# A change to a kernel

A Trainium2 kernel in raw Bass. Each change is traced through the code before it is run; then its result is given, and at the end why.

## The inputs

From the reference program:

~~~python
D_MODEL = 1024
BATCH = 1
SEQ = 1024
DEPTH = 1
DEC_BATCH = 1
DEC_SEQ = 32
PAST_LEN = 256
CHUNK = 64
N_META = 16
A_HEADS = 8
A_KV_HEADS = 2
A_GROUP = A_HEADS // A_KV_HEADS
A_HEAD_DIM = 64
A_Q = A_HEADS * A_HEAD_DIM
A_KV = A_KV_HEADS * A_HEAD_DIM
IDX_HEADS = 8
IDX_DIM = 64
IDX_Q = IDX_HEADS * IDX_DIM
TOPK_MAX = 256
Q_BLOCK = 128
B_HEADS = 4
B_KEY_DIM = 128
B_VAL_DIM = 128
B_KW = B_HEADS * B_KEY_DIM
B_WIDTH = B_HEADS * B_VAL_DIM
REC_BLOCK = 16
D_FF = 2816
ALPHA = (2.0 * DEPTH) ** 0.25
BETA = (8.0 * DEPTH) ** -0.25
LN_EPS = 1e-5
RMS_EPS = 1e-6
NEG_INF = -1e30
IN_SPLIT = (A_Q, A_KV, A_KV, IDX_Q, IDX_DIM, IDX_HEADS, B_KW, B_KW, B_WIDTH, B_WIDTH, D_MODEL, D_MODEL)
IN_TOTAL = A_Q + 2 * A_KV + IDX_Q + IDX_DIM + IDX_HEADS + 2 * B_KW + 2 * B_WIDTH + 2 * D_MODEL
kernel_name = 'hybrid_dsa_hgrn2_streaming_step'
_drawn_inputs = setup_inputs
def setup_inputs(seed: int = 0) -> dict:
    key = jax.random.key(seed)
    ks = iter(jax.random.split(key, 64))
    def nrm(shape, scale=1.0):
        return jax.random.normal(next(ks), shape, jnp.float32) * scale
    din = D_MODEL ** -0.5
    in_scales = (din, din, din * BETA, din, din, din, din, din, din * BETA, din, din, din)
    w_in = jnp.concatenate([nrm((DEPTH, D_MODEL, n), s) for n, s in zip(IN_SPLIT, in_scales)], axis=-1)
    return {
        'x_prompt': nrm((BATCH, SEQ, D_MODEL)),
        'x_sample': nrm((DEC_BATCH, DEC_SEQ, D_MODEL)),
        'cache_k': nrm((DEPTH, DEC_BATCH, PAST_LEN, A_KV_HEADS, A_HEAD_DIM)),
        'cache_v': nrm((DEPTH, DEC_BATCH, PAST_LEN, A_KV_HEADS, A_HEAD_DIM), BETA),
        'cache_kidx': nrm((DEPTH, DEC_BATCH, PAST_LEN, IDX_DIM)),
        'state_hgrn': nrm((DEPTH, DEC_BATCH, B_HEADS, B_KEY_DIM, B_VAL_DIM), 0.5),
        'meta': nrm((N_META, D_MODEL)),
        'ln1_g': 1.0 + nrm((DEPTH, D_MODEL), 0.02),
        'ln1_b': nrm((DEPTH, D_MODEL), 0.02),
        'ffn1_wg': nrm((DEPTH, D_MODEL, D_FF), din),
        'ffn1_wu': nrm((DEPTH, D_MODEL, D_FF), din),
        'ffn1_wd': nrm((DEPTH, D_FF, D_MODEL), (D_FF ** -0.5) * BETA),
        'w_in': w_in,
        'lb_param': nrm((DEPTH + 1, B_KW), 0.1),
        'g_norm': 1.0 + nrm((DEPTH, B_HEADS, B_VAL_DIM), 0.02),
        'w_a_proj': nrm((DEPTH, A_Q, D_MODEL), (A_Q ** -0.5) * BETA),
        'w_b_proj': nrm((DEPTH, B_WIDTH, D_MODEL), (B_WIDTH ** -0.5) * BETA),
        'w_out': nrm((DEPTH, D_MODEL, D_MODEL), din * BETA),
        'ln2_g': 1.0 + nrm((DEPTH, D_MODEL), 0.02),
        'ln2_b': nrm((DEPTH, D_MODEL), 0.02),
        'ffn2_wg': nrm((DEPTH, D_MODEL, D_FF), din),
        'ffn2_wu': nrm((DEPTH, D_MODEL, D_FF), din),
        'ffn2_wd': nrm((DEPTH, D_FF, D_MODEL), (D_FF ** -0.5) * BETA),
        'ln3_g': 1.0 + nrm((DEPTH, D_MODEL), 0.02),
        'ln3_b': nrm((DEPTH, D_MODEL), 0.02),
    }
def setup_inputs(seed=0):
    import zlib
    import numpy as np
    out = dict(_drawn_inputs(seed))
    spreads = {}
    factors = {'cache_k': 5.162,
     'cache_v': 3.524,
     'cache_kidx': 3.097,
     'state_hgrn': 3.796,
     'g_norm': 33.451,
     'ln2_g': 7.743,
     'ln2_b': 16.633,
     'ln3_g': 22.963,
     'ln3_b': 23.809}
    for name, (base, spread) in spreads.items():
        noise = np.random.default_rng([zlib.crc32(name.encode()), seed]).standard_normal(out[name].shape)
        drawn = base * np.exp(spread * noise) if base else spread * noise
        out[name] = __import__('jax').numpy.asarray(drawn.astype(out[name].dtype))
    for name, factor in factors.items():
        out[name] = (out[name] * factor).astype(out[name].dtype)
    return out
~~~

## The kernel

This version passes the check below. Parts that the changes do not touch are left out, as marked.

~~~python
import itertools
import math
from contextlib import ExitStack
import concourse.bass as bass
from concourse import mybir
F32 = mybir.dt.float32
F32R = mybir.dt.float32r
BF16 = mybir.dt.bfloat16
I32 = mybir.dt.int32
ALU = mybir.AluOpType
ACT = mybir.ActivationFunctionType
AX = mybir.AxisListType
P = 128
D = 1024
KD = D // P
N_META, SEQ, DEC, PAST = 16, 1024, 32, 256
LP = N_META + SEQ
T = LP + DEC
# ... lines 19 to 27 left out
HEADS, DH = 8, 64
QB = 128
NB = SEQ // QB
# ... lines 31 to 33 left out
BH, DK = 4, 128
# ... lines 35 to 52 left out
class Core:
    IDENT, Y, H_HI, H_LO = 0, 512, 34816, 69120
    UP_RAW, UP_HI, UP_LO, DN_RAW, DN_HI, DN_LO = 103424, 119808, 136192, 152576, 160768, 168960
# ... lines 56 to 58 left out
    STAGE, V_TOK, SMALL, K_TOK = 139328, 147904, 204224, 205248
# ... lines 60 to 62 left out
    def sem(self, name):
        self.sems.append(self.nc.alloc_semaphore(name=name))
        return self.sems[-1]
# ... lines 66 to 69 left out
    def at(self, offset, name, shape, dtype=F32):
        return self.nc.alloc_sbuf_tensor_at(name, shape, dtype, offset=BASE + offset)
# ... lines 72 to 78 left out
        at = self.next
# ... lines 80 to 83 left out
    t0, n = TT[tile]
# ... lines 85 to 93 left out
class Load:
# ... lines 95 to 111 left out
    def identity(self, pool):
        ident = self.c.ident
# ... lines 114 to 118 left out
        t0, n = TT[t]
# ... lines 120 to 132 left out
        t0, n = TT[t]
# ... lines 134 to 156 left out
        for dst, part in ((self.gamma, "_g"), (self.beta, "_b")):
# ... lines 158 to 160 left out
        t0, w = CHUNKS[n]
# ... lines 162 to 240 left out
        at = lambda o, n, s, d=F32: c.at(o, f"{name}_{n}", s, d)
        sem = lambda n: c.sem(f"{name}_{n}")
        self.up_raw = at(c.UP_RAW, "up_raw", [P, 2, KD, 2 * P])
        self.up_hi = at(c.UP_HI, "up_hi", [P, 2, 2, KD, P], F32R)
        self.up_lo = at(c.UP_LO, "up_lo", [P, 2, 2, KD, P], F32R)
        self.dn_raw = at(c.DN_RAW, "dn_raw", [P, 2, D])
        self.dn_hi, self.dn_lo = at(c.DN_HI, "dn_hi", [P, 2, D], F32R), at(c.DN_LO, "dn_lo", [P, 2, D], F32R)
# ... lines 248 to 253 left out
        self.up_in, self.dn_in = sem("up_in"), sem("dn_in")
        self.up_hi_done, self.up_lo_done, self.dn_hi_done, self.dn_lo_done = sem("uphi"), sem("uplo"), sem("dnhi"), sem("dnlo")
# ... lines 256 to 315 left out
        t0, w = CHUNKS[n]
# ... lines 317 to 333 left out
        t0, w = CHUNKS[n]
# ... lines 335 to 359 left out
        t0, w = CHUNKS[n]
# ... lines 361 to 374 left out
        t0, w = CHUNKS[n]
# ... lines 376 to 393 left out
def front(c, block, dram, st):
# ... lines 395 to 414 left out
    def _(pe):
# ... lines 416 to 438 left out
        pe.wait_ge(f.dn_lo_done, 1)
# ... lines 440 to 511 left out
class LastNorm:
# ... lines 513 to 551 left out
        t0, n = TT[t]
# ... lines 553 to 575 left out
    def normalise(self, act, t):
# ... lines 577 to 579 left out
        if t < R:
            act.wait_ge(self.f.up_lo_done if t < 2 else self.f.dn_lo_done, 2 * GROUPS if t < 2 else GROUPS)
# ... lines 582 to 618 left out
class QueryStack:
    def __init__(self, c, name, stack, pairs):
        self.stack, self.pairs = stack, pairs
        self.hi_done, self.lo_done, self.crossed = (c.sem(f"{name}_{n}") for n in ("qhi", "qlo", "qx"))
# ... lines 623 to 627 left out
    def heads(self, act, n, tile):
        for here, _, head, cols, q in self.parts(n, tile):
            act.activation(self.stack[here, head, cols], q, ACT.Copy).then_inc(self.hi_done, 1)
    def rests(self, dve, n, tile):
# ... lines 632 to 634 left out
        for i, (_, there, head, cols, q) in enumerate(self.parts(n, tile)):
            dve.wait_ge(self.lo_done, 4 * n + i + 1)
            dve.tensor_copy(self.stack[there, head, cols], q).then_inc(self.crossed, 1)
# ... lines 638 to 640 left out
class Projection:
# ... lines 642 to 656 left out
        self.at = {x: k for k, x in enumerate(order)}
# ... lines 658 to 660 left out
        for col, m, at in self.tiles[n]:
# ... lines 662 to 666 left out
    def split_hi(self, act, n):
# ... lines 668 to 670 left out
        act.activation(self.hi[self.buffer(n)], self.raw[:, n % 2], ACT.Copy).then_inc(self.hi_done, 1)
# ... lines 672 to 676 left out
        t0, w = CHUNKS[i]
# ... lines 678 to 685 left out
    def drain(self, act, n, i, outs, func=ACT.Copy, scale=1.0):
        t0, w = CHUNKS[i]
# ... lines 688 to 693 left out
    at, out = 0, {}
# ... lines 695 to 700 left out
SP = {"aq": 0, "ga": 4, "gb": 12, "bg": 20}
# ... lines 702 to 720 left out
class Decay:
# ... lines 722 to 734 left out
        sem = lambda n: c.sem(f"rc_{n}")
# ... lines 736 to 754 left out
    def decay(self, act, s_mm, scores):
# ... lines 756 to 761 left out
        act.wait_ge(self.sig_done, 1 + BH)
        for h in range(BH):
            act.activation(fx[:, h, :], fx[:, h, :], ACT.Sigmoid).then_inc(self.sig_done, 1)
        act.wait_ge(self.sig_done, 1 + 2 * BH)
        act.activation(self.rest[:], self.lb[:], ACT.Copy, scale=-1.0, bias=1.0).then_inc(self.rest_done, 1)
# ... lines 767 to 771 left out
        h, t0 = self.quarters[n % self.NQ]
# ... lines 773 to 811 left out
        h, t0 = self.quarters[n % self.NQ]
# ... lines 813 to 815 left out
class Recurrence:
# ... lines 817 to 824 left out
        sem = lambda n: c.sem(f"rc_{n}")
# ... lines 826 to 842 left out
        t0, w = self.span(n)
# ... lines 844 to 849 left out
        t0, w = self.span(n)
# ... lines 851 to 855 left out
        t0, w = self.span(n)
# ... lines 857 to 863 left out
        t0, w = self.span(n)
# ... lines 865 to 871 left out
        t0, w = self.span(n)
# ... lines 873 to 887 left out
    def keep_turned(self, act, n, dst, done, turned):
        t0, w = self.span(n)
# ... lines 890 to 893 left out
        act.activation(dst[0:w, n % 2, :], self.ps_kv[0:w, :], ACT.Copy).then_inc(done, 1)
    def sample_state_grown(self, dve):
# ... lines 896 to 898 left out
        dve.tensor_tensor(by_head(self.sample_state[:]), by_head(self.sample_state[:]),
                          self.g[:, :, self.NRT:self.NRT + 1].broadcast_to([P, BH, DK]), ALU.mult).then_inc(self.st_done, 1)
    def mask(self, dve, n):
        t0, w = self.span(n)
# ... lines 903 to 906 left out
        dve.tensor_scalar(dst, self.ps_ao[0:w, 0:BH * w], 1e30, -1e30, ALU.min, ALU.max).then_inc(self.bounded, 1)
        dve.wait_ge(self.bounded, n + 1)
        dve.tensor_tensor(self.by_head(dst), self.by_head(dst),
                          self.causal[0:w, 0:w].unsqueeze(1).broadcast_to([w, BH, w]), ALU.mult).then_inc(self.att_done, 1)
    def add(self, dve, n):
# ... lines 912 to 921 left out
        dve.tensor_tensor(by_head(self.state[:, 1 - n % 2]), by_head(self.grown_state[:]),
                          self.g[:, :, n:n + 1].broadcast_to([P, BH, DK]), ALU.mult).then_inc(self.st_done, 1)
    def keep_out(self, dve, n):
        t0, w = self.span(n)
        dve.wait_ge(self.out_mm, n + 1)
        dve.tensor_copy(self.rq[:, :, t0:t0 + w], self.by_head(self.ps_ao[:, 0:BH * w])).then_inc(self.out_done, 1)
def index_and_project(c, block, dram, st, f, norm):
# ... lines 929 to 941 left out
    sem = lambda n: c.sem(f"ix_{n}")
# ... lines 943 to 973 left out
        sem(n) for n in ("kidx_in", "wi_mm", "wi", "kidx_mm", "ks", "kx"))
# ... lines 975 to 978 left out
    units = []
# ... lines 980 to 989 left out
    blocks = [(n, b, QB) for n, b in enumerate(range(1, NB))] + [(NB - 1, "s", DEC)]
    def scores(b, rows):
        at, keys = SCORE_AT[b]
        return c.score[0:rows, at:at + keys]
    @block.sync
    def _(sp):
# ... lines 996 to 1004 left out
        for n in range(3):
            t0, w = CHUNKS[n]
            sp.wait_ge(norm.shifted, KD * (n + 1))
            sp.dma_start(c.y_spill[:, :, t0:t0 + w], c.y[:, :, t0:t0 + w]).then_inc(h_out[n], 16)
# ... lines 1009 to 1018 left out
        sp.dma_start(dram["new_v_p"][0:N_META, :], c.v_meta[:]).then_inc(tok_out, 16)
        sp.dma_start(dram["new_v_p"][N_META:LP, :].rearrange("(n p) m -> p n m", p=P), c.v_tok[:, 0:SEQ // P, :]).then_inc(tok_out, 16)
# ... lines 1021 to 1024 left out
    def _(pool):
# ... lines 1026 to 1029 left out
        for n in range(4, NTL):
            if n == NI + 2:
                pool.wait_ge(queries.crossed, 16)
                pool.iota(dist[:].bitcast(I32), [[-1, LP]], base=LP - P, channel_multiplier=1).then_inc(dist_set, 1)
            if n == NI + 6:
                pool.wait_ge(s_mm, len(units))
# ... lines 1036 to 1038 left out
    def _(pe):
# ... lines 1040 to 1068 left out
        for t, (t0, n) in enumerate(TT):
# ... lines 1070 to 1072 left out
        pe.wait_ge(queries.crossed, 16)
# ... lines 1074 to 1088 left out
        for what, n in order:
# ... lines 1090 to 1101 left out
    def _(act):
# ... lines 1103 to 1120 left out
        for n in range(NI):
# ... lines 1122 to 1132 left out
            else:
                act.wait_ge(queries.crossed, 4)
                act.activation(k_hi[0:DH], ik, ACT.Copy).then_inc(k_hi_done, 1)
# ... lines 1136 to 1169 left out
        act.wait_ge(queries.crossed, 16)
# ... lines 1171 to 1183 left out
        for what, n in order:
# ... lines 1185 to 1190 left out
            elif what == "K":
                act.wait_ge(dc.scaled, 2 * dc.NQ)
                for g in range(2):
                    act.activation(c.ka_hi[halves[g], g, :], c.ak[halves[g], 0:LP], ACT.Copy).then_inc(ka_hi_done, 1)
# ... lines 1195 to 1197 left out
    def _(dve):
# ... lines 1199 to 1223 left out
        dve.tensor_scalar(wi[:, 1:NB, :], turned[:, 0:NB - 1, 0:HEADS], scale, None, ALU.mult).then_inc(wi_done, 1)
        dve.tensor_scalar(wi[0:DEC, NB, :], turned[0:DEC, NB - 1, 0:HEADS], scale, None, ALU.mult).then_inc(wi_done, 1)
        dve.wait_ge(ki_turned, 1)
        for t, (t0, n) in enumerate(TT):
# ... lines 1228 to 1241 left out
        dve.wait_ge(acc_done, len(units))
# ... lines 1243 to 1288 left out
        with dve.Fori(0, 31) as r:
# ... lines 1290 to 1301 left out
            dve.wait_ge(d, r * per + (at + 1 + len(blocks)))
            dve.tensor_scalar(take[:], cnt[:], TOPK - 0.5, bit_f[:, 0:1], ALU.is_ge, ALU.mult).then_inc(d, 1)
            dve.wait_ge(d, r * per + (at + 2 + len(blocks)))
# ... lines 1305 to 1336 left out
        for what, n in order:
# ... lines 1338 to 1360 left out
LOOK = 2
REC_SHARE, NORM_SHARE = 0.62, 0.92
def pass_order(att_blocks, n_rec):
    units = att_blocks * HEADS
# ... lines 1365 to 1382 left out
    out, done, normed = rec[0:5] + [("Q", 0)] + rec[5:ahead] + [("c", 0)], ahead, 0
    for i, part in enumerate(att):
        out.append(part)
# ... lines 1386 to 1388 left out
        while done == len(rec) and normed < len(norm) * min(1, (i / len(att) - REC_SHARE) / (NORM_SHARE - REC_SHARE)):
            out.append(norm[normed])
            normed += 1
    return out
def act_order(order):
    out, held = [], []
    for part in order:
        if part[0] == "S" and part[1] >= LOOK:
            held.append(part)
        else:
            out.append(part)
            if part[0] == "T":
                out += held
                held = []
    return out
def mixers(c, dram):
    nc = c.nc
    NT = len(TT)
    blocks = []
    for b in [0, 1, "meta", "s"] + list(range(2, NB)):
        if b == 0:
            blocks.append((N_META, QB, keys_of(0), True, c.dist0[:]))
        elif b == "meta":
            blocks.append((0, N_META, N_META, True, c.dist0[0:N_META, N_META:2 * N_META]))
# ... lines 1413 to 1418 left out
    units = [(b, h) for b in range(len(blocks)) for h in range(HEADS)]
    order = pass_order(len(blocks), Recurrence.NRT)
    piece_at, turn_at = {}, {}
    n_piece = n_turn = 0
    def first_key(b):
        return N_META if blocks[b][3] else 0
    def key_tiles(b):
        return (blocks[b][2] - first_key(b) + P - 1) // P
    def prompt_units(n):
        return sum(blocks[units[k][0]][3] for k in range(n + 1))
    def with_meta(n):
        return blocks[units[n][0]][3] and units[n][1] == HEADS - 1
    summed = list(itertools.accumulate(int(key_tiles(b) > 0 or with_meta(b * HEADS + h)) for b, h in units))
    for what, n in order:
        if what == "S":
            piece_at[n] = n_piece
            n_piece += len(pieces(blocks[units[n][0]][2]))
        elif what == "T":
            turn_at["T", n] = n_turn
            n_turn += (key_tiles(units[n][0]) + 3) // 4
            if with_meta(n):
                turn_at["M", units[n][0]] = n_turn
                n_turn += 1
        elif what == "X":
            turn_at["X", n] = n_turn
            n_turn += 1
    rq = c.rq
    with ExitStack() as st:
        places = [Region(c, c.H_HI, c.AQ), Region(c, c.DN_RAW, c.KK), Region(c, c.STAGE, c.V_TOK)]
# ... lines 1448 to 1451 left out
        sem = lambda n: c.sem(f"mx_{n}")
# ... lines 1453 to 1455 left out
        stack = sb("stack", [P, 2, HEADS, QB], F32R)
        ks_hi, ks_lo = sb("ks_hi", [P, 2, NS], F32R), sb("ks_lo", [P, 2, NS], F32R)
        halves = (slice(0, DH), slice(DH, P))
        qhi_done, qlo_done, crossed, khi_done, klo_done, k_crossed = (
            sem(n) for n in ("qhi", "qlo", "qx", "khi", "klo", "kx"))
        first_qlo_done, first_crossed = sem("qlo0"), sem("qx0")
        prob = sb("prob", [P, LOOK + 1, LP])
        prob_t = sb("prob_t", [P, 2, NT - 1, QB])
        meta, meta_t, meta_v = sb("meta", [P, 2, HEADS * N_META]), sb("meta_t", [P, QB]), sb("meta_v", [P, HEADS * DH])
        meta_set, meta_in, meta_done = sem("meta_set"), sem("meta_in"), sem("meta")
        peak, peak_s, bias = sb("peak", [P, 2, 3]), sb("peak_s", [P, 2, 3]), sb("bias", [P, 2])
        total, inv = sb("total", [P, 2, HEADS]), sb("inv", [P, HEADS])
        o_tok = sb("o_tok", [P, HEADS * DH])
        ps_s = [c.ps(st, f"mx_s{i}", [P, 512]) for i in range(2)]
        ps_t = [c.ps(st, f"mx_t{i}", [P, 512]) for i in range(2)]
        ps_o = c.ps(st, "mx_o", [P, 512])
        cache_in = sem("cache")
        kv_mm, kv_done, s_mm, peak_done, bias_done, exp_done, t_mm, t_done, o_mm, inv_done, otok_done = (
            sem(n) for n in ("kv_mm", "kv", "s_mm", "peak", "bias", "exp", "t_mm", "t", "o_mm", "inv", "otok"))
        gate = [sb(f"gate{h}", [P, T]) for h in range(BH)]
        gn, eps, ones = sb("gn", [P, BH]), sb("eps", [P, 1]), sb("ones", [P, P])
        sq, rms = (c.y[:, k:k + 2, :].rearrange("p a t -> p (a t)")[:, 0:3 * CW].rearrange("p (n t) -> p n t", n=3)
# ... lines 1478 to 1483 stand in the diff
        prep = [(c.av[:, LP:T], cv_tok[0:DEC, 2, :], DEC)]
        prep += [(ck_tok[:, n, :], ks_t[:, n * P:(n + 1) * P], P) for n in range(2)]
        c.wa_hi, c.wa_lo = c.at(c.WA_HI, "wa_hi", [P, KD, P], F32R), c.at(c.WA_LO, "wa_lo", [P, KD, P], F32R)
        wa_raw = c.at(c.K_TOK, "wa_raw", [P, KD, P])
        wa_in, wa_hi_done, wa_lo_done = sem("wa_in"), sem("wa_hi"), sem("wa_lo")
        Q1 = N_META + 2 * QB
        with nc.Block() as block:
            @block.sync
            def _(sp):
                r.load_state(sp)
                sp.wait_ge(meta_set, 1)
                for h in range(HEADS):
                    sp.dma_start(meta_v[N_META * h:N_META * (h + 1), DH * h:DH * (h + 1)],
                                 c.v_meta[:, DH * (h // 4):DH * (h // 4 + 1)]).then_inc(meta_in, 16)
                for part, spans in enumerate(((0, Q1), (LP, T), (Q1, LP))):
                    for a, z in (spans,):
                        sp.dma_start(c.aq[:, :, a:z], c.spill[SP["aq"]:SP["aq"] + 4, :, a:z].rearrange("n p t -> p n t")).then_inc(aq_in[part], 16)
                    if part == 0:
# ... lines 1502 to 1504 left out
                for h in range(BH):
                    sp.dma_start(gate[h][:], c.spill[SP["bg"] + h]).then_inc(gate_in, 16)
# ... lines 1507 to 1512 stand in the diff
                pool.memset(ones[:], 1.0 / DK).then_inc(cst, 1)
                pool.memset(eps[:], RMS_EPS).then_inc(cst, 1)
                pool.wait_ge(cst, 2)
                normed = 0
                for what, n in order:
                    if what == "Q" and n >= 1:
                        q0, m = blocks[n][0:2]
                        pool.wait_ge(gated, normed)
                        pool.wait_ge(crossed, 2 * n - 2)
                        for g_ in range(2):
                            q = c.aq[halves[g_], :, q0:q0 + m]
                            pool.wait_ge(qhi_done, 2 * n + g_ + 1)
# ... lines 1525 to 1528 left out
                        for g_ in range(2):
                            pool.wait_ge(crossed, 2 * n - 2 + g_)
                            pool.tensor_copy(stack[halves[1 - g_], n % 2, 4 * g_:4 * g_ + 4, 0:m],
                                             c.aq[halves[g_], :, q0:q0 + m]).then_inc(crossed, 1)
                        stacked = n
                        if n == 5:
                            pool.wait_ge(crossed, 2 * n)
                            pool.wait_ge(wa_hi_done, 1)
                            pool.tensor_tensor(c.wa_lo[:], wa_raw[:], c.wa_hi[:].bitcast(F32), ALU.subtract).then_inc(wa_lo_done, 1)
                            pool.wait_ge(wa_lo_done, 1)
                    elif what == "q":
                        if n == 0:
                            pool.wait_ge(gate_in, 16 * (1 + BH))
                        pool.wait_ge(crossed, 2 * stacked)
                        pool.tensor_tensor(gate[n][:], gate[n][:], gn[:, n:n + 1].broadcast_to([P, T]), ALU.mult).then_inc(gate_scaled, 1)
                        pool.wait_ge(gate_scaled, n + 1)
                        pool.wait_ge(sq_done, 3 * n + 3)
                        pool.tensor_tensor(rq[:, n, :], rq[:, n, :], gate[n][:], ALU.mult).then_inc(gated, 1)
                        normed = n + 1
            @block.tensor
            def _(pe):
                def cache():
                    pe.wait_ge(cache_in, 32)
                    for m, (src, dst, rows) in enumerate(prep):
                        if m >= 2:
                            pe.wait_ge(kv_done, m - 1)
                        pe.transpose(ps_t[m % 2][0:rows, 0:P], src, c.ident[:]).then_inc(kv_mm, 1)
                def scores(n):
                    b, h = units[n]
                    q0, m, keys, prompt, _ = blocks[b]
                    hi, lo = (k_hi, k_lo) if prompt else (ks_hi, ks_lo)
                    if h == 0:
                        if b == 0:
                            pe.wait_ge(first_crossed, 2)
                        else:
                            pe.wait_ge(crossed, 2 * b)
# ... lines 1565 to 1572 left out
                def turn(n):
                    b, h = units[n]
                    m, keys, k1 = blocks[b][1], blocks[b][2], first_key(b)
                    tiles = key_tiles(b)
                    if tiles:
                        pe.wait_ge(exp_done, n + 1)
                    if n == 0:
                        pe.wait_ge(kv_done, len(prep) + 1)
                    for j, k in enumerate(range(0, tiles, 4)):
                        x = turn_at["T", n] + j
                        if x >= 2:
                            pe.wait_ge(t_done, x - 1)
                        for i in range(k, min(k + 4, tiles)):
                            r = min(P, keys - k1 - i * P)
                            mm = pe.transpose(ps_t[x % 2][0:r, (i - k) * QB:(i - k) * QB + m],
                                              prob[0:m, n % (LOOK + 1), k1 + i * P:k1 + i * P + r], c.ident[0:m, 0:m])
                        mm.then_inc(t_mm, 1)
                    if with_meta(n):
                        x = turn_at["M", b]
                        pe.wait_ge(meta_done, prompt_units(n))
                        pe.wait_ge(t_done, x - 1)
                        pe.transpose(ps_t[x % 2][:, 0:m], meta[0:m, b % 2, :], c.ident[0:m, 0:m]).then_inc(t_mm, 1)
                def values(n):
                    b, h = units[n]
                    q0, m, keys, prompt, _ = blocks[b]
                    tiles, k1 = key_tiles(b), first_key(b)
                    if h == 0 and b >= 1:
                        pe.wait_ge(otok_done, b)
                    vt = v_tok if prompt else cv_tok
                    kv = slice(DH * (h // 4), DH * (h // 4) + DH)
                    for i in range(tiles):
                        if i % 4 == 0:
                            pe.wait_ge(t_done, turn_at["T", n] + i // 4 + 1)
                        r = min(P, keys - k1 - i * P)
                        mm = pe.matmul(ps_o[0:m, h * DH:(h + 1) * DH], prob_t[0:r, n % 2, i, 0:m], vt[0:r, i, kv],
                                       start=h == i == 0, stop=not prompt and h == HEADS - 1 and i == tiles - 1)
                    if with_meta(n):
                        if b == 0:
                            pe.wait_ge(meta_in, 16 * HEADS)
                        pe.wait_ge(t_done, turn_at["M", b] + 1)
                        mm = pe.matmul(ps_o[0:m, :], meta_t[:, 0:m], meta_v[:], start=tiles == 0, stop=True)
                    if tiles or with_meta(n):
                        mm.then_inc(o_mm, 1)
                def turn_out(b):
# ... lines 1617 to 1619 left out
                    pe.wait_ge(t_done, x - 1)
                    for j in range(4):
                        mm = pe.transpose(ps_t[x % 2][:, j * QB:j * QB + m], o_tok[0:m, j * P:(j + 1) * P], c.ident[0:m, 0:m])
                    mm.then_inc(t_mm, 1)
# ... lines 1624 to 1656 left out
            def _(act):
                def make_stack(b):
                    q0, m = blocks[b][0:2]
                    for part in range(1 if b < 3 else 2 if b == 3 else 3):
                        act.wait_ge(aq_in[part], 16)
                    if b >= 2:
                        act.wait_ge(s_mm, piece_at[HEADS * (b - 1)])
                    for g_ in range(2):
                        act.activation(stack[halves[g_], b % 2, 4 * g_:4 * g_ + 4, 0:m], c.aq[halves[g_], :, q0:q0 + m],
                                       ACT.Copy).then_inc(qhi_done, 1)
                def softmax(n):
# ... lines 1668 to 1672 left out
                    act.activation(prob[0:m, n % (LOOK + 1), 0:keys], prob[0:m, n % (LOOK + 1), 0:keys], ACT.Exp, bias=bias[0:m, n % 2:n % 2 + 1],
                                   scale=2.0 ** -(h + 1), accum_out=total[0:m, b % 2, h:h + 1]).then_inc(exp_done, 1)
                def keep_turned(n):
# ... lines 1676 to 1678 left out
                    for j, k in enumerate(range(0, tiles, 4)):
                        x = turn_at["T", n] + j
                        act.wait_ge(t_mm, x + 1)
# ... lines 1682 to 1685 left out
                        if full:
                            ins = act.activation(prob_t[:, n % 2, k:k + full, 0:m],
                                                 ps_t[x % 2][:, 0:full * QB].rearrange("p (k q) -> p k q", q=QB)[:, :, 0:m], ACT.Copy)
                        if full < cnt:
                            r = keys - k1 - (k + full) * P
                            ins = act.activation(prob_t[0:r, n % 2, k + full, 0:m], ps_t[x % 2][0:r, full * QB:full * QB + m], ACT.Copy)
                        ins.then_inc(t_done, 1)
                    if with_meta(n):
                        x = turn_at["M", b]
                        act.wait_ge(t_mm, x + 1)
                        if b >= 1:
                            act.wait_ge(o_mm, summed[HEADS * b - 1])
                        act.activation(meta_t[:, 0:m], ps_t[x % 2][:, 0:m], ACT.Copy).then_inc(t_done, 1)
                for what, n in act_order(order):
                    if what == "k":
                        r.keep_keys(act, n)
                    elif what == "v":
                        r.keep_values(act, n)
                    elif what == "q":
                        for i, (t0, w) in enumerate(CHUNKS):
# ... lines 1706 to 1710 left out
                    elif what == "Q":
                        make_stack(n)
                        if n == 1:
                            act.wait_ge(kv_done, len(prep) + 1)
                            for g_ in range(2):
                                act.activation(ks_hi[halves[g_], g_, :], ks_t[halves[g_], :], ACT.Copy).then_inc(khi_done, 1)
                    elif what == "S":
                        softmax(n)
                    elif what == "T":
                        keep_turned(n)
                    elif what == "X":
                        q0, m = blocks[n][0:2]
                        x = turn_at["X", n]
                        act.wait_ge(t_mm, x + 1)
                        act.activation(c.aq[:, :, q0:q0 + m], ps_t[x % 2][:].rearrange("p (j q) -> p j q", j=4)[:, :, 0:m],
                                       ACT.Copy).then_inc(t_done, 1)
                        if n == 3:
                            act.wait_ge(kv_done, len(prep) + 1)
                            act.wait_ge(wa_in, 32)
                            act.activation(c.wa_hi[:], wa_raw[:], ACT.Copy).then_inc(wa_hi_done, 1)
                    elif what == "n":
                        for i, (t0, w) in enumerate(CHUNKS):
                            act.wait_ge(r_mm, 3 * n + i + 1)
                            if n >= 1:
                                act.wait_ge(on_done, 3 * n + i - 2)
                            act.activation(rms[:, i, 0:w], ps_n[i][:, 0:w], ACT.Sqrt, bias=eps[:]).then_inc(rms_done, 1)
            @block.vector
            def _(dve):
# ... lines 1739 to 1758 left out
                def peaks(n):
# ... lines 1760 to 1762 left out
                    if n > LOOK:
                        last = n - LOOK - 1
                        dve.wait_ge(t_mm, turn_at["T", last] + (key_tiles(units[last][0]) + 3) // 4)
                        dve.wait_ge(meta_done, prompt_units(last))
                    if n >= 2:
                        dve.wait_ge(bias_done, n - 1)
                    for i, (k0, w) in enumerate(parts):
                        x = piece_at[n] + i
                        dve.wait_ge(s_mm, x + 1)
                        dve.tensor_tensor_reduce(prob[0:m, n % (LOOK + 1), k0:k0 + w], ps_s[x % 2][0:m, 0:w], far[:, k0:k0 + w], 1.0,
                                                 -3.0e38, ALU.subtract, ALU.max, peak[0:m, n % 2, i:i + 1]).then_inc(peak_done, 1)
                    dve.wait_ge(peak_done, piece_at[n] + len(parts))
                    if n >= 2:
                        dve.wait_ge(exp_done, n - 1)
                    dve.tensor_scalar(peak_s[0:m, n % 2, 0:len(parts)], peak[0:m, n % 2, 0:len(parts)], -2.0 ** -(h + 1), 3.0e38,
                                      ALU.mult, ALU.min, accum_out=bias[0:m, n % 2:n % 2 + 1]).then_inc(bias_done, 1)
                def keep_meta(n):
                    b, h = units[n]
                    m = blocks[b][1]
                    dve.wait_ge(exp_done, n + 1)
                    if blocks[b][3]:
                        earlier = [x for x in range(b - 1) if blocks[x][3] and x % 2 == b % 2]
                        if h == 0 and earlier:
                            dve.wait_ge(t_mm, turn_at["M", earlier[-1]] + 1)
                        dve.tensor_copy(meta[0:m, b % 2, N_META * h:N_META * (h + 1)],
                                        prob[0:m, n % (LOOK + 1), 0:N_META]).then_inc(meta_done, 1)
                def outputs(b):
                    q0, m = blocks[b][0:2]
                    dve.wait_ge(o_mm, summed[HEADS * b + HEADS - 1])
                    if b >= 1:
                        dve.wait_ge(otok_done, b)
                    dve.reciprocal(inv[0:m, :], total[0:m, b % 2, :]).then_inc(inv_done, 1)
                    dve.wait_ge(inv_done, b + 1)
                    if b >= 1:
                        dve.wait_ge(t_mm, turn_at["X", b - 1] + 1)
                    dve.tensor_tensor(o_tok[0:m, :].rearrange("p (h d) -> p h d", h=HEADS),
                                      ps_o[0:m, :].rearrange("p (h d) -> p h d", h=HEADS),
                                      inv[0:m, :].unsqueeze(2).broadcast_to([m, HEADS, DH]), ALU.mult).then_inc(otok_done, 1)
                for what, n in order:
                    if what == "c":
                        for m, (src, dst, rows) in enumerate(prep):
                            dve.wait_ge(kv_mm, m + 1)
                            dve.tensor_copy(dst, ps_t[m % 2][0:rows, 0:P]).then_inc(kv_done, 1)
                        dve.tensor_copy(ks_t[:, PAST:NS], c.ak[:, LP:T]).then_inc(kv_done, 1)
                    elif what == "a":
                        r.mask(dve, n)
                    elif what == "u":
                        r.add(dve, n)
                    elif what == "o":
                        r.keep_out(dve, n)
                    elif what == "Q":
                        if n == 0:
                            stack_rests(0)
                        if n == 2:
                            dve.wait_ge(kv_done, len(prep) + 1)
                            key_rests(ks_t[:], ks_hi, ks_lo)
                    elif what == "S":
                        peaks(n)
                    elif what == "T":
                        if n == 0 or n % HEADS == HEADS - 1:
                            keep_meta(n)
                    elif what == "V":
                        if n + 1 < len(units) and (n + 1) % HEADS < HEADS - 1:
                            keep_meta(n + 1)
                        if n % HEADS == HEADS - 1:
                            outputs(n // HEADS)
                    elif what == "r":
                        h, i = n // 3, n % 3
                        t0, w = CHUNKS[i]
                        out = rq[:, h, t0:t0 + w]
                        dve.wait_ge(rms_done, n + 1)
                        dve.reciprocal(rms[:, i, 0:w], rms[:, i, 0:w]).then_inc(rinv_done, 1)
                        dve.wait_ge(rinv_done, n + 1)
                        dve.wait_ge(gated, h + 1)
                        dve.tensor_tensor(out, out, rms[:, i, 0:w], ALU.mult).then_inc(on_done, 1)
def back(c, block, dram, st):
    wa = dram["w_a_proj"].rearrange("(k p) m -> p k m", p=P)
    wb = dram["w_b_proj"].rearrange("(k p) m -> p k m", p=P)
    wo = dram["w_out"].rearrange("(k p) m -> p k m", p=P)
    at = lambda o, n, s, d=F32: c.at(o, f"mo_{n}", s, d)
# ... lines 1843 to 1849 stand in the diff
    sig = [[at(o, f"sig{t}{g}", [P, T]) for g, o in enumerate(os)]
           for t, os in enumerate(((c.UP_HI, c.UP_HI + 4288), (c.UP_HI + 8576, c.DN_HI + 12288)))]
    pa, pb = at(c.PAIR, "pa", [P, CW]), at(c.PAIR + 1536, "pb", [P, CW])
# ... lines 1853 to 1859 stand in the diff
        sem(n) for n in ("xhi", "xlo", "uphi", "uplo", "dnhi", "dnlo"))
    up_mm, mul_done, sum_done, mhi_done, mix_done, dn_mm, y_done = (
        sem(n) for n in ("up_mm", "mul", "sum", "mhi", "mix", "dn_mm", "y"))
# ... lines 1863 to 1869 left out
    def _(sp):
        def load_sig(t, n, j, g):
            t0, w = CHUNKS[n]
            sp.dma_start(sig[j][g][:, t0:t0 + w], c.spill[(SP["ga"], SP["gb"])[g] + t + j][:, t0:t0 + w]).then_inc(sig_in[n], 16)
# ... lines 1874 to 1887 stand in the diff
                        sp.wait_ge(mul_done, 6 * (t - 2) + 4 * n + 4)
# ... lines 1889 to 1895 stand in the diff
                    f.load_up_first(sp, j)
        sp.wait_ge(up_lo_done, KD - 1)
        sp.wait_ge(dn_lo_done, KD)
        f.load_down_first(sp)
# ... lines 1900 to 1904 left out
    def _(act):
        def split_up(t):
            act.wait_ge(up_in, 32 * t)
            if t >= 2:
# ... lines 1909 to 1920 stand in the diff
            if n == 0:
                split_up(1)
# ... lines 1923 to 1965 left out
    def _(pool):
        def rest_up(t):
            pool.wait_ge(up_hi_done, t)
            pool.tensor_tensor(up_lo[:, t % 2], up_raw[:], up_hi[:, t % 2].bitcast(F32),
# ... lines 1970 to 1976 stand in the diff
            rest_down(t)
            rest_down(t + 1)
# ... lines 1979 to 1992 left out
    def _(pe):
        def up(i, x):
# ... lines 1995 to 2000 left out
            for g in range(2):
                if i == 0 and j == 0:
                    pe.wait_ge(x_lo_done, 2 * n + g + 1)
# ... lines 2004 to 2009 left out
        def down(i, n):
            t0, w = CHUNKS[n]
            if n == 0:
                pe.wait_ge(dn_lo_done, 2 * i + 2)
# ... lines 2014 to 2055 left out
        pe.wait_ge(f.dn_lo_done, 1)
# ... lines 2057 to 2075 left out
    def _(dve):
# ... lines 2077 to 2096 left out
        def sums(i, n):
            t0, w = CHUNKS[n]
            if i == 0:
                dve.wait_ge(y_in[n], 16)
# ... lines 2101 to 2110 left out
        def operand_rests(n):
            t0, w = CHUNKS[n]
            for g in range(2):
                dve.wait_ge(x_hi_done, 2 * n + g + 1)
                if n == 2 and g == 1:
                    dve.wait_ge(x_lo_done, 5)
                dve.tensor_tensor(x_lo[:, g, :, t0:t0 + w], outs[g][:, :, t0:t0 + w],
                                  x_hi[:, g, :, t0:t0 + w].bitcast(F32), ALU.subtract).then_inc(x_lo_done, 1)
# ... lines 2119 to 2166 left out
def build(nc, dram):
    c = Core(nc)
    c.spill = nc.dram_tensor("spill", (N_SPILLED, P, T), F32, kind="Internal").ap()
    c.y_spill = nc.dram_tensor("y_spill", (P, KD, T), F32, kind="Internal").ap()
    c.ident = c.at(c.IDENT, "ident", [P, P])
# ... lines 2172 to 2192 left out
def kernel(**inputs):
# ... lines 2194 to 2198 left out
    for name, a in inputs.items():
# ... lines 2200 to 2207 left out
        dram[name] = nc.dram_tensor("in_" + name, a.shape, F32, kind="ExternalInput").ap()
    for name, shape, _ in _OUTS:
        dram[name] = nc.dram_tensor("out_" + name, shape, F32, kind="ExternalOutput").ap()
# ... lines 2211 to 2213 left out
~~~

## The check

Each version is built for the chip and then run in the instruction-level simulator with its race detector on. The run must end, and the outputs must be finite and agree with the reference within bounds. A version can fail by a data race, a semaphore race, a deadlock, NaN or inf, wrong values, a read of memory that it has not written, or a refusal by the build. The simulator fills memory that was never written with NaN and refuses most reads of bytes that still belong to an earlier tile.

## Change 1, to the kernel above

~~~diff
--- before.py
+++ after.py
@@ -1478,6 +1478,7 @@
                    for k in (4, 6))
         ps_n = [c.ps(st, f"mx_n{i}", [P, 512]) for i in range(3)]
         r = Recurrence(c, dram, c.decay, ps_n, sb)
+        y_half = sem("y_half")
         gate_in, cst, aq_in = sem("gate"), sem("cst"), [sem(f"aq_in{i}") for i in range(3)]
         sq_done, r_mm, rms_done, rinv_done, on_done, gated, gate_scaled = (
             sem(n) for n in ("sq", "r_mm", "rms", "rinv", "on", "gated", "gate_scaled"))
@@ -1507,6 +1508,9 @@
                 for k, name in ((0, "w_a_proj"), (4, "w_b_proj")):
                     sp.dma_start(wa_raw[:, k:k + 4, :], dram[name].rearrange("(k p) m -> p k m", p=P)[:, :, 0:P]).then_inc(wa_in, 16)
                 r.store_states(sp)
+                sp.wait_ge(on_done, 3 * BH)
+                sp.dma_start(c.y[:, 4:8, :], c.y_spill[:, 4:8, :]).then_inc(y_half, 16)
+                sp.wait_ge(y_half, 16)
             @block.gpsimd
             def _(pool):
                 pool.memset(meta_v[:], 0.0).then_inc(meta_set, 1)
@@ -1843,7 +1847,8 @@
     sem = lambda n: c.sem(f"mo_{n}")
     outs = (c.aq, c.rq)
     x_hi, x_lo = at(c.H_HI, "x_hi", [P, 2, 4, T], F32R), at(c.H_LO, "x_lo", [P, 2, 4, T], F32R)
-    up_raw, dn_raw = at(c.DN_RAW, "up_raw", [P, KD, P]), at(c.DN_RAW + 4096, "dn_raw", [P, KD, P])
+    up_raw = at(c.DN_RAW, "up_raw", [P, KD, P])
+    dn_raw = [at(o, f"dn_raw{i}", [P, KD, P]) for i, o in enumerate((c.DN_RAW + 4096, c.K_TOK))]
     up_hi, up_lo = at(c.UP_LO, "up_hi", [P, 2, KD, P], F32R), at(c.UP_LO + 8192, "up_lo", [P, 2, KD, P], F32R)
     mix_hi, mix_lo = at(c.DN_HI, "mix_hi", [P, 2, 2, CW], F32R), at(c.DN_HI + 6144, "mix_lo", [P, 2, 2, CW], F32R)
     dn_hi, dn_lo = at(177920, "dn_hi", [P, 2, KD, P], F32R), at(177920 + 8192, "dn_lo", [P, 2, KD, P], F32R)
@@ -1853,7 +1858,7 @@
     with ExitStack() as own:
         ps = [[c.ps(own, f"mo_ps{n}{i}", [P, 512]) for i in range(2)] for n in "ab"]
         ps_dn = [c.ps(own, f"mo_psd{i}", [P, 512]) for i in range(4)]
-    up_in, dn_in = sem("up_in"), sem("dn_in")
+    up_in, dn_in = sem("up_in"), [sem(f"dn_in{i}") for i in range(2)]
     sig_in = [sem(f"sig_in{n}") for n in range(3)]
     y_in = [sem(f"y_in{n}") for n in range(3)]
     x_hi_done, x_lo_done, up_hi_done, up_lo_done, dn_hi_done, dn_lo_done = (
@@ -1874,14 +1879,18 @@
         def load_up(t):
             for src, k in ((wa, 0), (wb, 4)):
                 sp.dma_start(up_raw[:, k:k + 4, :], src[:, :, t * P:(t + 1) * P]).then_inc(up_in, 16)
+        def load_down(t):
+            sp.dma_start(dn_raw[t == 1][:], wo[:, t, :].rearrange("p (n m) -> p n m", m=P)).then_inc(dn_in[t == 1], 16)
         load_up(1)
+        for t in range(2):
+            load_down(t)
         for t in range(KD):
             if t >= 2:
                 sp.wait_ge(up_lo_done, t - 1)
                 load_up(t)
-            if t >= 1:
-                sp.wait_ge(dn_lo_done, t)
-            sp.dma_start(dn_raw[:], wo[:, t, :].rearrange("p (n m) -> p n m", m=P)).then_inc(dn_in, 16)
+            if t >= 2:
+                sp.wait_ge(dn_lo_done, t if t >= 3 else 1)
+                load_down(t)
             if t % 2 == 0:
                 for n, (t0, w) in enumerate(CHUNKS):
                     if t >= 2:
@@ -1889,7 +1898,7 @@
                     for j, g in ((0, 0), (0, 1), (1, 0), (1, 1)):
                         load_sig(t, n, j, g)
                     if t == 0:
-                        sp.dma_start(c.y[:, :, t0:t0 + w], c.y_spill[:, :, t0:t0 + w]).then_inc(y_in[n], 16)
+                        sp.dma_start(c.y[:, 0:4, t0:t0 + w], c.y_spill[:, 0:4, t0:t0 + w]).then_inc(y_in[n], 16)
             if t == 1:
                 norm.load(sp, dram)
                 for j in range(2):
@@ -1909,12 +1918,12 @@
                 act.wait_ge(up_mm, 6 * (t // 2) - 1 + t % 2)
             act.activation(up_hi[:, t % 2], up_raw[:], ACT.Copy).then_inc(up_hi_done, 1)
         def split_down(t):
-            act.wait_ge(dn_in, 16 * (t + 1))
+            act.wait_ge(dn_in[t == 1], 16 * max(1, t) if t != 1 else 16)
             if t == 0:
                 act.wait_ge(x_lo_done, 6)
             if t >= 2:
                 act.wait_ge(dn_mm, 24 * (t // 2))
-            act.activation(dn_hi[:, t % 2], dn_raw[:], ACT.Copy).then_inc(dn_hi_done, 1)
+            act.activation(dn_hi[:, t % 2], dn_raw[t == 1][:], ACT.Copy).then_inc(dn_hi_done, 1)
         for n, (t0, w) in enumerate(CHUNKS):
             for g in range(2):
                 act.activation(x_hi[:, g, :, t0:t0 + w], outs[g][:, :, t0:t0 + w], ACT.Copy).then_inc(x_hi_done, 1)
@@ -1970,7 +1979,7 @@
                                ALU.subtract).then_inc(up_lo_done, 1)
         def rest_down(t):
             pool.wait_ge(dn_hi_done, t + 1)
-            pool.tensor_tensor(dn_lo[:, t % 2], dn_raw[:], dn_hi[:, t % 2].bitcast(F32),
+            pool.tensor_tensor(dn_lo[:, t % 2], dn_raw[t == 1][:], dn_hi[:, t % 2].bitcast(F32),
                                ALU.subtract).then_inc(dn_lo_done, 1)
         rest_up(1)
         for t in range(0, KD, 2):
~~~

### Trace

1. The hunks in order.
   - Hunk 1 (mixers): new semaphore `y_half`.
   - Hunk 2 (mixers, sync queue): after `r.store_states(sp)`, a wait `on_done >= 3 * BH` = 12, a DMA of `c.y[:, 4:8, :]` from `c.y_spill`, and a wait for 16 on `y_half`.
   - Hunk 3 (back): `dn_raw` becomes two tiles, at `c.DN_RAW + 4096` and at `c.K_TOK` (4096 bytes each).
   - Hunk 4: `dn_in` becomes two semaphores.
   - Hunk 5 (back, sync): `load_down(t)`; loads 0 and 1 go before the loop; for t >= 2 a wait on `dn_lo_done`, then `load_down(t)`.
   - Hunk 6: the y reload in back covers only k 0:4.
   - Hunk 7 (act): `split_down` waits on `dn_in[t == 1]` and reads `dn_raw[t == 1]`.
   - Hunk 8 (pool): `rest_down` reads `dn_raw[t == 1]`.

2. Hunk 2: who else uses `c.y[:, 4:8]` in mixers? `sq, rms = (c.y[:, k:k + 2, :]... for k in (4, 6))`: sq lies in k 4..5, rms in k 6..7. The region holds 2*T = 2144 floats per partition, of which 3*CW are used. The DMA overwrites both. Every reader and writer of sq and rms must therefore have finished.
   - The last rms use is vector's `dve.tensor_tensor(out, out, rms[:, i, 0:w], ALU.mult).then_inc(on_done, 1)`. Part "r" runs n = 0..11 (`h, i = n // 3, n % 3`), giving 12 increments; `3 * BH` = 12. All multiplies are complete at that value.
   - Act's Sqrt into rms increments `rms_done`, waited by vector through `dve.wait_ge(rms_done, n + 1)`, so it is ordered before.
   - The reciprocal is ordered by `rinv_done`.

3. What about sq? The square writer increments `sq_done`, and TensorE reads sq for the ones-matmul, incrementing `r_mm`. Act waits `act.wait_ge(r_mm, 3 * n + i + 1)` before each Sqrt. At n = 3, i = 2 that is 12, so all matmuls into `ps_n` that read sq are done before the last Sqrt, hence before the last `on_done`. The write of sq precedes its matmul. The chain closes provided `r_mm` sits on the matmul (printed line left out, but act's use of `ps_n` after it demands this).

4. Do other tensors live in the `c.y[:, 4:8]` bytes? Y starts at 512, 8*1072*4 = 34304 bytes, ending at 34816 = H_HI. `sb` allocates from regions at H_HI up to AQ, DN_RAW up to KK, and STAGE up to V_TOK; none covers Y. The Recurrence takes `sb` too. Whether the decay code or other recurrence buffers use y slices is in left-out lines. The recurrence is finished before the norm: "while done == len(rec) and normed < ..." appends norm parts only after all of rec, and sq reads rq, which the recurrence makes. An unrelated user of the bytes of sq or rms that is live during the norm would already collide with them.

5. Is y_spill written before? `sp.dma_start(c.y_spill[:, :, t0:t0 + w], c.y[:, :, t0:t0 + w]).then_inc(h_out[n], 16)` is in index_and_project on the same queue. Must its completion be waited for? The y buffer is reused as sq, which needs that wait, and the base version reloads in back as well; the wait itself is not printed. The block boundary also stands between.

6. Deadlock from the new wait: is sync needed later in mixers? The wait comes last, after `r.store_states(sp)` and all loads including wa_raw. Nothing follows, so no engine in the block waits on later sync work. on_done 12 depends on `gated`, `gate_in` and the rest, all issued earlier. The block ends with y_half 16 received. No cycle appears.

7. Does y 4:8 survive to the end of the block? Pool, tensor, act and vector parts after the last "r" are attention parts; printed uses of c.y are only sq and rms. After "r" 11 comes pool's "q" 3, which reads gate and rq, not y. In back, hunk 6 loads 0:4, and `sums` waits `y_in[n] >= 16` at i == 0. For k >= 4 the data landed in the mixers block, followed by `sp.wait_ge(y_half, 16)` on sync and the block end. Whether the block end makes the other engines wait for sync is the same boundary used by wa_raw and rq reuse across blocks. Does back place anything in Y before `sums`? The printed buffers sit at H_HI, H_LO, DN_RAW, K_TOK, UP_LO, DN_HI, 177920, UP_HI and PAIR; the value of PAIR is not printed. If PAIR lay inside Y, the base full-y load at t == 0 would meet pa/pb as well, since pa and pb are used in every pass.

8. Hunk 3, layout. DN_RAW = 152576: up_raw at 152576..156672, dn_raw0 at 156672..160768 = DN_HI. dn_raw1 at K_TOK = 205248..209344. The neighbours are dn_hi 177920..186112 and dn_lo 186112..194304. In mixers `wa_raw = c.at(c.K_TOK, "wa_raw", [P, KD, P])` occupies exactly these 4096 bytes, so the space is in bounds. Does back still read wa_raw? wa for t = 0 was split into c.wa_hi and c.wa_lo in mixers: pool waits `wa_lo_done` after its subtract at n == 5. Back's `load_up(1)` starts from tile 1 in up_raw, and `rest_up(1)` starts from 1. So wa_raw is dead before back begins.

9. Could another buffer in back share K_TOK? Candidate: SMALL = 204224..205248 ends at K_TOK. The next-layer buffers from `f.load_up_first(sp, j)` and `f.load_down_first(sp)` use f's up_raw at 103424, dn_raw at 152576, all below 177152. `norm.load` and the LastNorm buffers are in left-out lines. LastNorm could use K_TOK, but no printed line places it there.

10. `f.load_down_first(sp)` writes f.dn_raw [P,2,D] at 152576..160768, over up_raw and dn_raw0. It waits `up_lo_done >= KD - 1` = 7 and `dn_lo_done >= KD` = 8. All split and rest reads are then finished, as pool's last rest_down follows act's split for each t. This guard holds under the new scheme.

11. Hunk 5, counts. Loads: t = 0 goes to buffer 0 (`t == 1` False, index 0), t = 1 to buffer 1, t = 2..7 to buffer 0. So dn_in[0] gets 16 for t=0, 32 for t=2, 48 for t=3, up to 112 for t=7. Act waits `16 * max(1, t)`: t=0 gives 16, t=2 gives 32, t=3 gives 48, t=7 gives 112. All match. For t = 1, dn_in[1] waits 16. Expression precedence: `16 * max(1, t) if t != 1 else 16` parses as the conditional over the whole product. Indexing a Python list by bool is legal.

12. Reuse guard of buffer 0: load 2 waits `dn_lo_done >= 1`, meaning rest_down(0) is done. rest_down(0) waited `dn_hi_done >= 1`, so act's read is also done. Load 3 waits `dn_lo_done >= 3`: rests 0, 1, 2 done. Load 7 waits 7. Rests run in order on pool: `rest_down(t)`, `rest_down(t + 1)` for t = 0, 2, 4, 6. Pool increments for t and t+1: is value 1 reachable only from rest 0? rest_down(1) waits dn_hi_done >= 2, and act increments in order. On GpSimd, completion is counted per instruction; the cores may start instruction N+1 before N ends, but completion of N+1 on every core follows N on that core. The wait of 1 thus names rest 0, as the former `dn_lo_done >= 1` before load 1 did.

13. dn_in[0] increments in flight: load 2 is issued only after load 0 was waited for and used, so two loads never share the count together. Load 1 has its own semaphore, which is what makes the concurrent pair 0 and 1 safe under the skill's warning on two in-flight DMAs sharing one semaphore.

14. Do loads 0 and 1 issue too early? They go after `load_up(1)`, before the loop. What occupied dn_raw0 (156672..160768) in mixers belongs to a finished block: the region DN_RAW to KK of `sb`. Base load 0 at t = 0 had no wait either, so position changes little. Load 1 into K_TOK follows wa_raw's reader as in step 8.

15. Deadlock in back: sync order at t = 2 is up_lo_done >= 1, load_up(2), dn_lo_done >= 1, load_down(2), then `mul_done >= 4*n + 4`. dn_lo_done 1 needs split_down(0), which needs x_lo_done 6 and dn_in[0] 16. All of these precede. At t = 1 sync has no dn wait and goes straight to norm.load and `f.load_up_first`. Were those formerly held by `dn_lo_done >= 1`? In the base, at t = 1, `sp.wait_ge(dn_lo_done, t)` stood before `norm.load(sp, dram)` and `f.load_up_first(sp, j)`. That wait implied x_lo_done 6, so it may have carried ordering for these loads.

16. Where do those loads write? f.up_raw is at UP_RAW 103424..119808. Readers in back of that span: x_hi at H_HI is 34816 + 2*4*1072*4 = 69120, x_lo ends at 103424. Exactly adjacent, no overlap. sig begins at UP_HI = 119808. c.aq and c.rq bases are not printed; the bound `Region(c, c.H_HI, c.AQ)` puts AQ above H_HI.

17. If AQ lay at UP_RAW, act's `x_hi` copies and vector's `operand_rests` would read outs bytes while the loads write; removal of the dn_lo_done wait would then expose them. aq is 4*1072*4 = 17152 bytes, rq the same. Layout: STAGE 139328 + 8576 = 147904 = V_TOK. DN_RAW to KK: KK is above 152576. H_HI..AQ must hold mixers' many tiles: four gates of 4288 = 17152, prob 3*1040*4 = 12480, prob_t about 8*2*512 = 8192 or more, stack 8192, meta, meta_v 2048, o_tok 2048, ks. aq and rq fill 34304 bytes together. Between 69120+34304 = 103424 and STAGE lies 35904 bytes, so AQ at 103424 or nearby looks plausible; sig in UP_HI also begins at 119808.

18. Test of that with sig: sig tiles begin at UP_HI = 119808, 119808+4288, 128384 and DN_HI+12288. Sync's `load_sig` at t = 0 writes three of them in 119808..132672 with no printed wait for x_hi or x_lo. If aq/rq overlapped them, the loads of t = 0 would race with act's reads of outs. So aq and rq avoid 119808..132672. aq from 103424 would end at 120576, overlapping 119808, so AQ is not 103424 itself. An aq or rq wholly inside 103424..119808 (16384 bytes) cannot fit 17152 bytes. A tile straddling 103424 from below would overlap x_lo's 69120..103424, which operand_rests writes while later outs are read. Hence neither overlaps UP_RAW unless racing already.

19. Norm.load writes gamma and beta; their offsets are not printed. The mixers' residents there are dead; wa_hi/wa_lo (WA_HI unprinted) stay live in back for tile 0, read by TensorE in up(0). The old wait dn_lo_done >= 1 did not cover all of TensorE's reads, but it did cover act, vector and pool operand work, so its loss removes protection for outs readers. For gamma/beta the SMALL slot of 1024 bytes is plausible. No printed collision.

20. `load_up_first(sp, j)` for j 0,1 fills f.up_raw, read only by later code with up_in. Its semaphores are untouched by the change.

21. Weighing. Counts of dn_in, reuse guards, and on_done all close. The riskiest access is the early y DMA over sq and rms, closed by `sp.wait_ge(on_done, 3 * BH)` with the r_mm and rms_done chain. The residual doubt is an unprinted tenant of K_TOK in back and the dropped wait before `norm.load`. The forecast is a pass.

Verdict before the run: it passes the check (chance of passing: 80 in 100).

### Result

The version failed with a data race.

~~~text
RaceCondition: Single-core race (core 0)
WRITE(ffn2_up_raw_12415) without proper synchronization with prior op READ(aq_2418) which is DVE instruction #1764, but this WRITE is only synchronized with DVE instructions through #1763. The current op is SDMA packets on HWDGE queue of SP (qSPDynamicHW) engines 0,1,2,3,4,5,6,7,8,9,10,11,12,13,14,15 (#156 on engine 0).
Prior Instruction I-15936 : DVE TensorTensor wait:S[mo_xhi]>=1 out=[dt.float32r@mo_x_lo_12389_set:[[8576, 128], [1072, 4], [1, 384]]] in=[dt.float32@aq_2418_set:[[4288, 128], [1072, 4], [1, 384]], dt.float32@mo_x_hi_12388_set:[[8576, 128], [1072, 4], [1, 384]]] op=AluOpType.subtract  update:S[mo_xlo]++1
Current Instruction I-12455 :  SP DMACopy out=[dt.float32@ffn2_up_raw_12415_set:[[4096, 128], [256, 8], [1, 128]]] in=[dt.float32@in_ffn2_wg_set:[[2816, 128], [360448, 8], [1, 128]]] queue=qSPDynamicHW mode=Copy oob_is_err=True cce_op=AluOpType.bypass single_packet=False ant_dge_precooked=True  update:S[ffn2_up_first0]+=16
~~~

## Trying a fix

Steps 15 and 17 name the fault, which step 18 wrongly dismissed: DVE #1764, waiting for mo_xhi>=1, reads aq_2418 in operand_rests(0), while SP's DMA #156 overwrites those bytes as ffn2_up_raw_12415. Restoring dn_lo_done >= 1 before norm.load orders both prefetches after x_lo_done 6.

~~~diff
--- before.py
+++ after.py
@@ -1901,4 +1901,5 @@
                         sp.dma_start(c.y[:, 0:4, t0:t0 + w], c.y_spill[:, 0:4, t0:t0 + w]).then_inc(y_in[n], 16)
             if t == 1:
+                sp.wait_ge(dn_lo_done, 1)
                 norm.load(sp, dram)
                 for j in range(2):
~~~

The count 1 follows rest_down(0), split_down(0) and all six operand rests, so the prefetch cannot precede a read of aq. Both early down loads remain ahead of the wait, and the inputs of rest_down(0) need no later sync work, so no cycle is visible. The weaker count at t = 2 guards only buffer 0. An unprinted tenant of K_TOK later in back is the main remaining risk, and passing is likely. Chance of passing: 87 in 100.

The patched version passed the check.

The run confirms that holding the prefetch behind `dn_lo_done` 1 closes the race; the patched version was not run on a chip. The patch cures the fault but orders more than the `aq` reads need: `norm.load`, whose offsets are not printed, waits too, and both wait for `rest_down(0)`, while `x_lo_done` 6 already follows every printed read of `aq` in `operand_rests`. Both early down loads stay. The run did not test the other hunks alone.

## Why change 1 failed

A DMA that overwrites bytes has to be ordered after the last read of their old contents; a place later in the program of another queue gives no such order. Before the change, `sp.wait_ge(dn_lo_done, t)` at t = 1 gave it, through `split_down(0)`.

The rule comes from the message and the code. The page "Trainium Architecture — The Big Picture" of the Trainium skill calls unsynchronised concurrent access a real hazard, so a chip could compute `x_lo`, and possibly `x_hi`, from weight bytes.

The trace in hindsight. Step 18 went wrong. Step 15 had found the dropped wait and its link to `x_lo_done` 6, and step 19 named the `outs` readers as those losing protection. Between the two, step 18 dismissed the overlap: "Hence neither overlaps UP_RAW unless racing already". It assumed that `aq` starting below 103424 would race with the writes of `x_lo`.

A printed line refutes that: `if n == 2 and g == 1:` / `dve.wait_ge(x_lo_done, 5)`. It holds the last write of `x_lo` until all earlier subtracts, including those reading `aq`, have finished. Such a guard makes sense where the tail of `x_lo` lies on `aq`.

The arithmetic fits. `aq` takes 17152 bytes; if it ends at `UP_HI`, 119808, it starts at 102656, which is 768 bytes inside `x_lo`, and covers all of `UP_RAW`, 103424 to 119808. That start is inferred; the message confirms only that `aq` and `up_raw` overlap. Step 17's guess, "103424 or nearby", was therefore likely close, and its warning about a load over `aq` was right. Step 21 called the early y DMA the riskiest access and kept the dropped wait only as a residual doubt before `norm.load`, not before `f.load_up_first`.

Two smaller slips do not decide the case. Step 7 puts pool's "q" 3 after "r" 11, but `dve.wait_ge(gated, h + 1)` makes the multiply of "r" 11 wait for it. Step 20 names `up_in` for the prefetch, while the message shows it incrementing `ffn2_up_first0`.

To carry over. When a change drops, weakens or moves a wait, follow everything that the wait implied for the later instructions on the same queue, and treat an otherwise unexplained guard such as `dve.wait_ge(x_lo_done, 5)` as a hint that buffers may overlap.
